# A change to a kernel

A Trainium2 kernel in raw Bass for eight cores. Each change is traced through the code before it is run; then its result is given, and at the end why.

## The inputs

From the reference program:

~~~python
D_MODEL = 2048
BATCH = 8
SEQ = 2048
DEPTH = 1
D_MIX = D_MODEL
ROPE_THETA = 10000.0
RMS_EPS = 1e-6
NEG_INF = -1e30
TINY = 1e-30
Q_BLOCK = 128
WIDTH_A = D_MIX // 2
HEAD_DIM_A = 128
N_HEADS_A = WIDTH_A // HEAD_DIM_A
N_KV_A = 2
GROUP_A = N_HEADS_A // N_KV_A
KV_A = N_KV_A * HEAD_DIM_A
CMP_BLOCK = 32
CMP_STRIDE = 16
CMP_HIDDEN = 256
SEL_BLOCK = 64
SEL_TOPK = 16
SEL_Q_CHUNK = 32
WIN_A = 512
FORCE_SCORE = 1e4
WIDTH_B = D_MIX - WIDTH_A
HEAD_DIM_B = 64
N_HEADS_B = WIDTH_B // HEAD_DIM_B
N_KV_B = 2
GROUP_B = N_HEADS_B // N_KV_B
KV_B = N_KV_B * HEAD_DIM_B
WIN_B = 128
IN_SIZES = (WIDTH_A, KV_A, KV_A, KV_A, KV_A, KV_A, KV_A, WIDTH_A, 3 * N_HEADS_A,
            WIDTH_B, KV_B, KV_B, WIDTH_B)
D_IN = 2 * WIDTH_A + 6 * KV_A + 3 * N_HEADS_A + 2 * WIDTH_B + 2 * KV_B
def setup_inputs(seed: int = 0) -> dict:
    key = jax.random.key(seed)
    ks = jax.random.split(key, 12)
    def nrm(k, shape, scale):
        return jax.random.normal(k, shape, jnp.float32) * scale
    flat_in = CMP_BLOCK * HEAD_DIM_A
    return {
        'x': nrm(ks[0], (BATCH, SEQ, D_MODEL), 1.0),
        'w_in': nrm(ks[1], (DEPTH, D_MODEL, D_IN), D_MODEL ** -0.5),
        'cmp_k_w1': nrm(ks[2], (DEPTH, flat_in, CMP_HIDDEN), flat_in ** -0.5),
        'cmp_k_w2': nrm(ks[3], (DEPTH, CMP_HIDDEN, HEAD_DIM_A), CMP_HIDDEN ** -0.5),
        'cmp_v_w1': nrm(ks[4], (DEPTH, flat_in, CMP_HIDDEN), flat_in ** -0.5),
        'cmp_v_w2': nrm(ks[5], (DEPTH, CMP_HIDDEN, HEAD_DIM_A), CMP_HIDDEN ** -0.5),
        'cmp_k_pos': nrm(ks[6], (DEPTH, CMP_BLOCK, HEAD_DIM_A), 0.1),
        'cmp_v_pos': nrm(ks[7], (DEPTH, CMP_BLOCK, HEAD_DIM_A), 0.1),
        'sinks': nrm(ks[8], (DEPTH, N_HEADS_B), 1.0),
        'w_out': nrm(ks[9], (DEPTH, D_MIX, D_MODEL), D_MIX ** -0.5),
        'norm_g': 1.0 + nrm(ks[10], (DEPTH, D_MODEL), 0.01),
        'final_g': 1.0 + nrm(ks[11], (D_MODEL,), 0.01),
    }
~~~

## The kernel

This version passes the check below. Parts that the changes do not touch are left out, as marked.

~~~python
import math
from contextlib import ExitStack
import numpy as np
import ml_dtypes
import concourse.bass as bass
import concourse.mybir as mybir
from concourse.bass_utils import run_bass_kernel_spmd
F32 = mybir.dt.float32
BF16 = mybir.dt.bfloat16
ALU = mybir.AluOpType
ACTF = mybir.ActivationFunctionType
S = 2048
D = 2048
NT = 16
NQG = 4
RMS_EPS = 1e-6
TINY = 1e-30
NEGBIG = -30000.0
def flat(ap3):
    return ap3.rearrange("p a b -> p (a b)")
def bc_mid(ap2d, n):
    a = ap2d.ap
    return bass.AP(ap2d.tensor, ap2d.offset, [list(a[0]), [0, n]] + [list(x) for x in a[1:]])
def bc_last(ap2d, n):
    a = ap2d.ap
    return bass.AP(ap2d.tensor, ap2d.offset, [list(x) for x in a] + [[0, n]])
def _consts():
# ... lines 28 to 30 left out
    def tab(d):
        inv = (np.float32(10000.0) ** (-(np.arange(0, d, 2, dtype=np.float32)) / np.float32(d))).astype(np.float32)
        ang = (pos[:, None] * inv[None, :]).astype(np.float32)
        return np.cos(ang).astype(np.float32), np.sin(ang).astype(np.float32)
    cA, sA = tab(128)
# ... lines 36 to 40 left out
    js = np.arange(32) * 64
    ov = ((cs[:, None] < js[None, :] + 64) & (cs[:, None] + 32 > js[None, :])).astype(np.float32)
    ovp = np.zeros((128, 32), np.float32)
    ovp[:127] = ov
    c["overlap"] = ovp.astype(bf)
    es = (np.arange(S)[None, :] // 64 == np.arange(32)[:, None]).astype(np.float32)
    esp = np.zeros((128, S), np.float32)
    esp[:32] = es
    c["esel"] = esp.astype(bf)
    t = np.arange(S)[:, None]
    j = np.arange(32)[None, :]
    cur = t // 64
    forced = (j == 0) | (j == cur) | (j == cur - 1)
    valid = (j * 64) <= t
    vmask = (valid & ~forced).astype(np.float32)
# ... lines 56 to 59 left out
def _tiled(w):
    return np.ascontiguousarray(w.reshape(16, 128, w.shape[1]).transpose(1, 0, 2))
# ... lines 62 to 83 left out
KC_KS_KW, VC_VS_VW, QA0, K1_V1, QA1, QB0, QB1, ZA0, ZA1, ZB0, ZB1, KB_VB, GATES = range(13)
WIDTH = [512] * 11 + [256, 24]
ROPED = (KC_KS_KW, QA0, K1_V1, QA1, QB0, QB1, KB_VB)
GATED = (ZA0, ZA1, ZB0, ZB1)
CHUNKS = {KC_KS_KW: 4, VC_VS_VW: 2, QA0: 4, K1_V1: 2, QA1: 4, QB0: 4, QB1: 4, ZA0: 4, ZA1: 4, ZB0: 4, ZB1: 4,
          KB_VB: 2, GATES: 0}
BANKS = (2, 0, 1)
LA = 4
NPX = 6
NKR = 4
NRT = 6
LB = 2
class Blk:
    pass
class Unit:
    pass
class Step:
    pass
class Order:
    def __init__(self):
        self.items = []
        self.blocks = []
        self.c = dict(n=0, j=0, r=0, rd=0, ra=0, kd=0, ka=0)
        self.bank_of = {}
        self.held = []
    def add(self, *item):
        self.items.append(item)
    def block(self, bid, tt, bank):
        c = self.c
        b = Blk()
        b.bid, b.tt, b.bank, b.w = bid, tt, bank, WIDTH[bid]
        b.prev = self.bank_of.get(bank)
        self.bank_of[bank] = b
        b.n, b.j, b.r, b.kd0, b.rd0 = c["n"], c["j"], c["r"], c["kd"], c["rd"]
        c["n"] += 1
        if bid in ROPED:
            c["r"] += 1
            c["rd"] += 1
            c["kd"] += 2 if bid == KB_VB else 1
        if bid in GATED:
            c["rd"] += 1
            c["kd"] += 1
        if bid == VC_VS_VW:
            c["ka"] += 1
        if bid in (VC_VS_VW, GATES) or bid in GATED:
            c["ra"] += 1
        if CHUNKS[bid]:
            c["j"] += 1
        b.rd, b.ra, b.kd, b.ka = c["rd"], c["ra"], c["kd"], c["ka"]
        early = bid in (KC_KS_KW, VC_VS_VW)
        b.tbank = 4 if early and b.j % 2 else 7
        b.tfree = max(0, b.j - 1) if early else b.j
        self.blocks.append(b)
        return b
    def dense(self, bid, tt):
        b = self.block(bid, tt, BANKS[self.c["n"] % 3])
        self.add("mm", b, 0, 16)
        if bid != GATES:
            self.held.append(b)
            if len(self.held) > 2:
                self.add("kt", self.held.pop(0))
    def turn(self):
        for b in self.held:
            self.add("kt", b)
        self.held = []
Q_SEL = {2: 0, 3: 1}
def steps_a(u):
    Q = u.Q
    if u.br == 0:
        return [(0, 0, 512, "cmp")]
    out = []
    if u.br == 2:
        for r in range(-4, 4):
            kt = 4 * Q + r
            if kt >= 0:
                out.append((kt, 0, (r + 5) * 128, (r + 4, "atri")) if r < 0 else (kt, r * 128, 512, (r, "tri")))
    else:
        for kt in range(0, 4 * Q + 4):
            r = kt - 4 * Q
            out.append((kt, 0, 512, None) if r < 0 else (kt, r * 128, 512, (r, "tri")))
    return out
def plan_a():
    groups = [(k, Q) for k in range(2) for Q in range(NQG)]
    longs, inside = [], {}
    for n in range(len(groups)):
        for g, br in ((0, 2), (1, 2), (2, 2), (0, 1), (3, 2), (1, 1), (2, 1), (3, 1)):
            longs.append((n, g, br))
    for i, (n, g, br) in enumerate(longs):
        if br == 1 and n + 1 < len(groups):
            inside[i + 1] = (n + 1, g, 0)
    inside[0], inside[1] = (0, 2, 0), (0, 3, 0)
    units = []
    seq = []
    def unit(n, g, br, pair):
        u = Unit()
        u.k, u.Q = groups[n]
        u.g, u.br, u.pair = g, br, pair
        u.h = 4 * u.k + g
        u.steps = []
        u.sel = (u.k * 2 + Q_SEL[u.Q]) if (br == 0 and g == 3 and u.Q >= 2) else None
        units.append(u)
        sl = steps_a(u)
        for si, (kt, lo, hi, mk) in enumerate(sl):
            s = Step()
            s.u, s.kt, s.lo, s.hi, s.mk = u, kt, lo, hi, mk
            s.first, s.last = si == 0, si == len(sl) - 1
            u.steps.append(s)
        return u
    seq += unit(0, 0, 0, 0).steps + unit(0, 1, 0, 1).steps
# ... lines 193 to 199 left out
def plan_b():
    units, steps = [], []
    for i in range(8):
        for H in range(8):
# ... lines 204 to 206 left out
            s = Step()
            s.u, s.first, s.last, s.mk = u, True, True, "band"
            u.steps = [s]
            units.append(u)
            steps.append(s)
    return units, steps
AU, ASTEP = plan_a()
NA = len(ASTEP)
BU, BSTEP = plan_b()
NU = len(AU) + len(BU)
def number(steps):
    f = mp = fin = 0
    last_of_pair = {}
    for s in steps:
        s.f = f
        f += 1
        if s.mk is not None:
            mp += 1
        s.mp = mp
        u = s.u
        if s.first:
            u.before = last_of_pair.get(u.pair)
            last_of_pair[u.pair] = u
        if s.last:
            fin += 1
            u.fin = fin
number(ASTEP + BSTEP)
def merge(o, steps, segments, us_step, la):
    t = 0.0
    ready = 0.0
    turns = []
    cur = None
    f0 = steps[0].f
    seg = None
    segs = list(segments)
    def due():
        while turns and turns[0][0] <= t:
            o.add("kt", turns.pop(0)[1])
    def piece(n):
        nonlocal cur, t, ready
        while n > 0 and (cur is not None or seg["todo"]):
            if cur is None:
                if t < ready:
                    return
                for item in seg["before"].get(seg["done"], ()):
                    o.add(*item)
                bid, tt = seg["todo"].pop(0)
                cur = [o.block(bid, tt, 2), 0]
            b, k0 = cur
            k1 = min(16, k0 + n)
            o.add("mm", b, k0, k1)
            t += (k1 - k0) * 0.22 * b.w / 512
            n -= k1 - k0
            seg["credit"] -= k1 - k0
            cur[1] = k1
            if k1 == 16:
                cur = None
                seg["done"] += 1
                ready = t + 3.0
                turns.append((t + 4.5, b))
    def flush():
        nonlocal t
        while cur is not None or seg["todo"]:
            t = max(t, ready)
            due()
            piece(16)
        for _, b in turns:
            o.add("kt", b)
        turns.clear()
    for i in range(len(steps) + la):
        if seg is not None and i > seg["last"]:
            flush()
            seg = None
        if seg is None and segs and i >= segs[0][0]:
            first, last, blocks, before = segs.pop(0)
            seg = dict(last=last, todo=list(blocks), before=before, done=0, credit=0.0,
                       rate=16.0 * len(blocks) / (last - first - 4))
        if f0 + i in TOPK_AT:
            o.add("topk", *TOPK_AT[f0 + i])
        if f0 + i in NBT_AT:
            o.add("nbt", NBT_AT[f0 + i])
        if i < len(steps):
            o.add("s", steps[i])
            t += 0.25
        due()
        if seg is not None:
            seg["credit"] += seg["rate"]
        if i >= la:
            s = steps[i - la]
            if seg is not None and seg["credit"] >= 1:
                piece(min(10, int(seg["credit"]) + 4) if s.first else min(4, int(seg["credit"])))
            o.add("v", s)
            t += us_step - 0.25
    if seg is not None:
        flush()
NBT_AT, TOPK_AT = {}, {}
for _u in AU:
    if _u.sel is not None:
        _w = [v for v in AU if v.br == 1 and v.k == _u.k and v.Q == _u.Q and v.g == 0][0]
        NBT_AT[_w.steps[0].f - 3] = _u
        for _i in range(4):
            TOPK_AT[_u.steps[0].f + LA + 2 + 3 * _i] = (_u, _i)
K1_STEP = [s for s in ASTEP if s.u.k == 1 and s.u.br != 0][0].f
def plan_order():
    o = Order()
# ... lines 312 to 350 left out
    o.turn()
    o.add("attn_a", dict(o.bank_of))
    merge(o, ASTEP, [(6, K1_STEP - 1, [(K1_V1, t) for t in range(NT)] + [(QA1, t) for t in range(NT)],
                      {17: [("load", "w_kbvb")]}),
# ... lines 355 to 360 left out
    o.add("load", "w_za1")
    o.add("attn_b", dict(o.bank_of))
    h = len(BSTEP) // 2
    merge(o, BSTEP, [(2, h - 1, [(QB1, t) for t in range(NT)], {}),
# ... lines 365 to 375 left out
ORDER = plan_order()
BLOCKS = ORDER.blocks
NB = len(BLOCKS)
def blk_of(bid, tt):
    return [b for b in BLOCKS if b.bid == bid and b.tt == tt][0]
R0, R1, QAW = "R0", "R1", "QAW"
SPACE = {KC_KS_KW: R0, VC_VS_VW: R1, QA0: QAW, K1_V1: R0, QA1: R1, KB_VB: R0, ZA0: R1, QB0: R0, QB1: R1, ZA1: R0,
         ZB0: R1, ZB1: R0}
LANDED = {KC_KS_KW: 1, VC_VS_VW: 1, QA0: 1, K1_V1: 3, QA1: 3, KB_VB: 4, ZA0: 4, QB0: 5, QB1: 5, ZA1: 6, ZB0: 6,
          ZB1: 7}
def alloc(nc, ctx):
    p = Prog()
    p.nc = nc
    def din(name, shape, dt=F32):
        return nc.dram_tensor(name, list(shape), dt, kind="ExternalInput").ap()
# ... lines 391 to 407 left out
    p.out_d = nc.dram_tensor("out", [S, D], F32, kind="ExternalOutput").ap()
    def sb(name, shape, dt):
        return ctx.enter_context(nc.sbuf_tensor(name, list(shape), dt))
    def sem(name):
        return ctx.enter_context(nc.semaphore(name))
# ... lines 413 to 419 left out
    KV = [sb(f"KV{k}", [128, 8224], BF16) for k in range(2)]
# ... lines 421 to 431 left out
    p.XO = [xo0[:, 0:2048], xo0[:, 2048:4096], xo1[:, 0:2048], xo1[:, 2048:4096]]
    p.WO.append(p.R1[:].rearrange("p (k c) -> p k c", k=16))
    p.VB = sb("VB", [128, NT, 2, 65], BF16)
    U = sb("U", [128, 8320], BF16)
# ... lines 436 to 438 left out
    p.ESEL = U[:, 5120:7168]
    p.SELB = U[:, 7168:8192].rearrange("p (s t) -> p s t", s=2)
    p.QB.append(U[:, 0:8192].rearrange("p (c t) -> p c t", c=4))
    px = sb("px", [128, NPX * 512], BF16)
    p.PX = [px[:, i * 512:(i + 1) * 512] for i in range(NPX)]
# ... lines 444 to 450 left out
    p.RT = [sb(f"rt{i}", [128, 192], F32) for i in range(NRT)]
    p.IDENT = sb("ident_s", [128, 128], BF16)
    p.GAW = sb("gaw", [128, 16, 24], BF16)
    p.GATES = sb("gates", [128, NT, 24], F32)
# ... lines 455 to 471 left out
    p.M8b = sb("m8b", [128, 8], F32)
    p.NB = sb("nb", [128, 4, 32], BF16)
    p.RD = sb("rd", [128, 8], F32)
    p.RD2 = sb("rd2", [128, 8], F32)
# ... lines 476 to 478 left out
    p.SC = [ctx.enter_context(nc.psum_tensor(f"sc{i}", [128, 1024], F32)) for i in range(1)]
    b2 = ctx.enter_context(nc.psum_tensor("bk2", [128, 512], F32))
    p.PVT = [ctx.enter_context(nc.psum_tensor(f"pvt{i}", [128, 1024], F32)) for i in range(2)]
    b7 = ctx.enter_context(nc.psum_tensor("bk7", [128, 512], F32))
    p.BK = [p.SC[0][:, 0:512], p.SC[0][:, 512:1024], b2[:], p.PVT[0][:, 0:512], p.PVT[0][:, 512:1024],
            p.PVT[1][:, 0:512], p.PVT[1][:, 512:1024], b7[:]]
    p.BKb = [b.bitcast(BF16) for b in p.BK]
    p.PVBANK = [(3, 4), (5, 6)]
    p.SCB = [p.SC[0][:], p.PVT[0][:]]
# ... lines 488 to 498 left out
    p.act_sq, p.act_ss, p.act_hb = sem("act_sq"), sem("act_ss"), sem("act_hb")
    p.act_pm, p.act_kr, p.act_kt, p.act_hid, p.act_cmp = (sem("act_pm"), sem("act_kr"), sem("act_kt"), sem("act_hid"),
                                                        sem("act_cmp"))
    p.act_p, p.act_selb, p.act_sink, p.act_s2 = sem("act_p"), sem("act_selb"), sem("act_sink"), sem("act_s2")
    p.dve_init, p.dve_rstd, p.dve_ht, p.dve_bias = sem("dve_init"), sem("dve_rstd"), sem("dve_ht"), sem("dve_bias")
    p.dve_pm, p.dve_kr, p.dve_gate = sem("dve_pm"), sem("dve_kr"), sem("dve_gate")
# ... lines 505 to 508 left out
def sync_program(p):
# ... lines 510 to 513 left out
    def rope_table(r):
        b = roped[r]
        if r >= NRT:
            e.wait_ge(p.dve_pm, roped[r - NRT].rd)
        if b.bid in (QB0, QB1, KB_VB):
            e.dma_start(out=p.RT[r % NRT][:, 0:96], in_=p.ropeB_d[b.tt]).then_inc(p.d_rt[r % NRT], 16)
        else:
            e.dma_start(out=p.RT[r % NRT][:], in_=p.ropeA_d[b.tt]).then_inc(p.d_rt[r % NRT], 16)
    e.dma_start(out=p.XIN[0], in_=xv[0]).then_inc(p.d_x[0], 16)
    e.dma_start(out=p.IDENT[:], in_=p.ident_d).then_inc(p.d_c1, 16)
    e.dma_start(out=p.GCOL[:], in_=p.gcol_d).then_inc(p.d_c1, 16)
    e.dma_start(out=p.XIN[1], in_=xv[1]).then_inc(p.d_x[1], 16)
# ... lines 526 to 530 left out
    for it in ORDER.items:
        if it[0] == "xm":
# ... lines 533 to 536 left out
            if t == 9:
# ... lines 538 to 541 left out
                for k in range(2):
                    e.dma_start(out=p.VCX[:, k, 129:161], in_=p.overlap_d).then_inc(p.d_ov, 16)
        elif it[0] == "kt":
            b = it[1]
            if b.bid in ROPED and b.r + NRT < len(roped):
                rope_table(b.r + NRT)
        elif it[0] == "attn_a":
            e.wait_ge(p.pe_hid, 4)
            e.dma_start(out=p.ESEL, in_=p.esel_d).then_inc(p.d_esel, 16)
        elif it[0] == "s":
            s = it[1]
            u = s.u
            if s.f < NA and u.br == 0 and u.g == 0 and u.Q >= 2:
                if ns:
                    e.wait_ge(p.dve_selc, ns)
# ... lines 557 to 559 left out
    for tt in range(NT):
        if tt == 0:
            e.wait_ge(p.pe_pv, NA + len(BSTEP))
        if tt == 2:
            e.wait_ge(p.pe_pm, NB)
        if tt >= 4:
            e.wait_ge(p.d_out[tt % 4], 16 * (tt // 4))
# ... lines 567 to 572 left out
    for tt in range(NT - 3, NT):
# ... lines 574 to 577 left out
def pool_program(p):
    e = p.nc.gpsimd
    LOADS = {"w0": KC_KS_KW, "w1": VC_VS_VW, "w2": QA0, "w3": K1_V1, "w4": QA1, "w_za0": ZA0, "w_qb0": QB0,
             "w_qb1": QB1, "w_za1": ZA1, "w_zb0": ZB0, "w_zb1": ZB1}
    def slab(dst, src, sem):
        for kc in range(0, 16, 8):
            e.dma_start(out=dst[:, kc:kc + 8, :], in_=src[:, kc:kc + 8, :]).then_inc(sem, 16)
    def space(bid):
        w = WIDTH[bid]
        return p.SPACE[SPACE[bid]][:, 0:16 * w].rearrange("p (k c) -> p k c", k=16)
    def load(nm):
# ... lines 589 to 624 left out
    for it in ORDER.items:
# ... lines 626 to 633 left out
        elif it[0] == "attn_a":
# ... lines 635 to 637 left out
            e.wait_ge(p.pe_hid, 4)
            e.memset(p.SELB, 0.0).then_inc(p.pool_selb, 1)
        elif it[0] == "s":
            s = it[1]
            if s.mk is None:
                continue
            e.wait_ge(p.act_p, s.f + 1)
            if s.mk == "band":
                px4 = p.PXB[s.f % 3].rearrange("p (b c) -> p b c", b=8)
                n = 4 if s.u.H else 2
                old = px4[:, 0:8:2, :] if s.u.H else px4[:, 2:8:4, :]
                own = px4[:, 1:8:2, :]
                e.affine_select(out=old, in_=old, pattern=[[0, n], [-1, 128]], compare_op=ALU.is_ge, fill=0.0,
                                base=-1, channel_multiplier=1)
                e.affine_select(out=own, in_=own, pattern=[[0, 4], [1, 128]], compare_op=ALU.is_ge, fill=0.0,
                                base=0, channel_multiplier=-1).then_inc(p.pool_m, 1)
                continue
            px = p.PX[s.f % NPX]
            if s.mk == "cmp":
                e.affine_select(out=px[0:127, 0:512], in_=px[0:127, 0:512], pattern=[[1, 512]],
                                compare_op=ALU.is_ge, fill=0.0, base=512 * s.u.Q - 31, channel_multiplier=-16
                                ).then_inc(p.pool_m, 1)
                continue
            c, kind = s.mk
            part = px[:, c * 128:(c + 1) * 128]
            if kind == "tri":
                e.affine_select(out=part, in_=part, pattern=[[1, 128]], compare_op=ALU.is_ge, fill=0.0, base=0,
                                channel_multiplier=-1).then_inc(p.pool_m, 1)
            else:
                e.affine_select(out=part, in_=part, pattern=[[-1, 128]], compare_op=ALU.is_ge, fill=0.0, base=-1,
                                channel_multiplier=1).then_inc(p.pool_m, 1)
def w_of(p, bid):
    if bid == GATES:
        return p.GAW[:], p.d_ga, 16
    w = WIDTH[bid]
    return (p.SPACE[SPACE[bid]][:, 0:16 * w].rearrange("p (k c) -> p k c", k=16), p.d_w[SPACE[bid]], 32 * LANDED[bid])
def pe_program(p):
    e = p.nc.tensor
    e.wait_ge(p.d_c1, 32)
    n_kt = 0
    n_nbt = 0
    def prep(t):
        e.wait_ge(p.act_hb, t + 1)
        for half in range(2):
            if t >= 1:
                e.wait_ge(p.dve_ht, 2 * t - 1 + half)
            for kc in range(half * 8, half * 8 + 8):
                i = e.transpose(out=p.BKb[5 + half][:, (kc % 8) * 128:(kc % 8 + 1) * 128],
                                in_=p.HB[t % 2][:, kc * 128:(kc + 1) * 128], identity=p.IDENT[:])
            i.then_inc(p.pe_tr, 1)
    def matmuls(b, k0, k1):
        w_, landed, count = w_of(p, b.bid)
        if k0 == 0:
            if b.tt == 0:
                e.wait_ge(landed, count)
            e.wait_ge(p.dve_ht, 2 * b.tt + 2)
            if b.prev is not None:
                e.wait_ge(p.dve_pm, b.prev.rd)
                e.wait_ge(p.act_pm, b.prev.ra)
        for kc in range(k0, k1):
            i = e.matmul(p.BK[b.bank][:, 0:b.w], lhsT=p.HT[:, kc, b.tt * 128:(b.tt + 1) * 128], rhs=w_[:, kc, :],
                         start=(kc == 0), stop=(kc == 15))
        if k1 == 16:
            i.then_inc(p.pe_pm, 1)
    def turn(b):
        e.wait_ge(p.dve_kr, b.kd)
        e.wait_ge(p.act_kr, b.ka)
        e.wait_ge(p.act_kt, b.tfree)
        e.wait_ge(p.act_selb, n_nbt)
        for c in range(CHUNKS[b.bid]):
            i = e.transpose(out=p.BKb[b.tbank][:, c * 128:(c + 1) * 128], in_=p.KR[b.j % NKR][:, c * 128:(c + 1) * 128],
                            identity=p.IDENT[:])
        i.then_inc(p.pe_kt, 1)
    def hidden(v):
        e.wait_ge(p.d_w[(R0, R1)[v]], 64)
        e.wait_ge(p.act_kt, blk_of(VC_VS_VW, NT - 1).j + 1)
        e.wait_ge(p.pool_pos, 4)
        e.wait_ge(p.dve_ht, 32)
        w1 = (p.R0, p.R1)[v][:].rearrange("p (l j) -> p l j", l=32)
        for jc in range(2):
            out = p.BK[3 + 2 * v + jc][:, 0:258].rearrange("p (h c) -> p h c", h=2)
            for l in range(32):
                a, m = divmod(l, 16)
                i = e.matmul(out, lhsT=w1[:, l, jc * 128:(jc + 1) * 128], rhs=p.CX[v][:, :, m, a:a + 129],
                             start=(l == 0), stop=(l == 31))
            i.then_inc(p.pe_hid, 1)
    def compressed(v):
        e.wait_ge(p.d_w2, 32)
        e.wait_ge(p.act_hid, 2 * v + 2)
        if v == 0:
            out = p.BK[3][:, 0:254].rearrange("p (h c) -> p h c", h=2)
            for jc in range(2):
                i = e.matmul(out, lhsT=p.W2[:, 0, jc, :], rhs=p.HID[:, 0, jc, :, :], start=(jc == 0), stop=(jc == 1))
# ... lines 731 to 736 left out
    def scores_a(s):
        u = s.u
        bank = p.BK[s.f % 2]
        qs = p.QYA[:, u.h, u.Q * 512 + s.lo:u.Q * 512 + s.hi]
        if s.first:
            e.wait_ge(p.act_kt, blk_of((QA0, QA1)[u.k], 4 * u.Q + 3).j + 1)
        if s.f >= 2:
            e.wait_ge(p.act_p, s.f - 1)
        if u.br == 0:
            i = e.matmul(bank[0:127, 0:512], lhsT=p.KCT[:, u.k, 0:127], rhs=qs, start=True, stop=True)
        else:
            b0 = s.lo + 128 if s.kt >= 4 * u.Q else s.lo
            biased = u.br == 1 and u.Q >= 2 and b0 < s.hi
            if biased and s.first:
                e.wait_ge(p.d_esel, 16)
                e.wait_ge(p.act_selb, 2 * u.k + Q_SEL[u.Q] + 1)
            i = e.matmul(bank[:, s.lo:s.hi], lhsT=p.KA[u.k][:, u.br - 1, s.kt * 128:(s.kt + 1) * 128], rhs=qs,
                         start=True, stop=not biased, skip_group_check=True)
            if biased:
                i = e.matmul(bank[:, b0:s.hi], lhsT=p.ESEL[:, s.kt * 128:(s.kt + 1) * 128],
                             rhs=p.SELB[:, Q_SEL[u.Q], b0:s.hi], start=False, stop=True, skip_group_check=True)
        i.then_inc(p.pe_s, 1)
    def values_a(s):
        u = s.u
        px = p.PX[s.f % NPX]
        e.wait_ge(p.act_p, s.f + 1)
        if s.mk is not None:
            e.wait_ge(p.pool_m, s.mp)
        if s.first:
            u.clear = [True, True]
            if u.before is not None:
                e.wait_ge(p.dve_pvfree, u.before.fin)
            if u.br != 0 and u.k == 0:
                e.wait_ge(p.act_pm, blk_of(VC_VS_VW, NT - 1).ra)
            elif u.br != 0:
                e.wait_ge(p.dve_pm, blk_of(K1_V1, NT - 1).rd)
        rows = 127 if u.br == 0 else 128
        vv = (p.VCX[0:127, u.k, 0:161], p.VS[u.k][:, s.kt, :], p.VW[u.k][:, s.kt, :])[u.br]
        for c in range(s.lo // 128, s.hi // 128):
            half = c // 2
            bank = p.BK[p.PVBANK[u.pair][half]]
            i = e.matmul(bank[:, (c % 2) * 256:(c % 2) * 256 + vv.shape[-1]],
                         lhsT=px[0:rows, c * 128:(c + 1) * 128], rhs=vv, start=u.clear[half], stop=False,
                         skip_group_check=True)
            u.clear[half] = False
        i.then_inc(p.pe_pv, 1)
    def left_out(u):
        e.wait_ge(p.dve_nb, 4 * u.sel + 4)
        e.wait_ge(p.act_selb, u.sel)
        e.wait_ge(p.act_kt, n_kt)
        for c in range(4):
            i = e.transpose(out=p.BKb[7][0:32, c * 128:(c + 1) * 128], in_=p.NB[:, c, :], identity=p.IDENT[:])
        i.then_inc(p.pe_nbt, 1)
    def scores_b(s):
        u = s.u
        e.wait_ge(p.act_p, s.f - 1)
        e.wait_ge(p.act_kt, blk_of((QB0, QB1)[u.i // 4], 2 * u.H + 1).j + 1)
        sc = p.SCB[s.f % 2]
        q = p.QB[u.i // 4][:, u.i % 4, u.H * 256:(u.H + 1) * 256]
        for kt, c0, q0, n in ((2 * u.H - 1, 0, 0, 128), (2 * u.H, 128, 0, 256), (2 * u.H + 1, 384, 128, 128)):
            if kt < 0:
                continue
            for h in range(2):
                r = slice(64 * h, 64 * h + 64)
                i = e.matmul(sc[:, h * 512 + c0:h * 512 + c0 + n], lhsT=p.KB[r, u.kvb, kt * 128:(kt + 1) * 128],
                             rhs=q[r, q0:q0 + n], start=True, stop=True, skip_group_check=True)
        i.then_inc(p.pe_s, 1)
    def values_b(s):
        u = s.u
        px = p.PXB[s.f % 3]
        e.wait_ge(p.pool_m, s.mp)
        e.wait_ge(p.dve_pvfree, u.before.fin)
        bank = p.BK[5 + u.pair]
        clear = True
        for h in range(2):
            for t in range(2):
                for own in range(2):
                    kt = 2 * u.H + t - 1 + own
                    if kt < 0:
                        continue
                    c = h * 512 + (2 * t + own) * 128
                    i = e.matmul(bank[:, (2 * h + t) * 65:(2 * h + t + 1) * 65], lhsT=px[:, c:c + 128],
                                 rhs=p.VB[:, kt, u.kvb, 0:65], start=clear, stop=False, skip_group_check=True)
                    clear = False
        i.then_inc(p.pe_pv, 1)
    for it in ORDER.items:
# ... lines 823 to 825 left out
        elif kind == "mm":
            matmuls(it[1], it[2], it[3])
        elif kind == "kt":
            turn(it[1])
            n_kt += 1
        elif kind == "hid":
            hidden(it[1])
        elif kind == "cout":
            compressed(it[1])
        elif kind == "attn_a":
            e.wait_ge(p.dve_pm, max(it[1][0].rd, it[1][1].rd))
            e.wait_ge(p.act_pm, max(it[1][0].ra, it[1][1].ra))
            e.wait_ge(p.act_cmp, 2)
            e.wait_ge(p.d_ov, 32)
        elif kind == "attn_b":
            e.wait_ge(p.dve_pm, max(it[1][0].rd, it[1][1].rd))
            e.wait_ge(p.act_pm, max(it[1][0].ra, it[1][1].ra))
            e.wait_ge(p.dve_pvfree, len(AU))
        elif kind == "s":
            if it[1].f < NA:
                scores_a(it[1])
            else:
                scores_b(it[1])
        elif kind == "v":
            if it[1].f < NA:
                values_a(it[1])
            else:
                values_b(it[1])
        elif kind == "nbt":
            left_out(it[1])
            n_nbt += 1
    e.wait_ge(p.dve_pvfree, NU)
    m = 0
    for tt in range(NT):
        e.wait_ge(p.act_kt, n_kt if tt == NT - 1 else n_kt - 1)
        for blk in (3, 0, 1, 2):
            if tt == 0:
                if blk == 3:
                    e.wait_ge(p.d_w[R1], 32 * 7)
                else:
                    e.wait_ge(p.d_wo[blk], 32)
            if m >= 4:
                e.wait_ge(p.dve_add, m - 3)
            for c in range(16):
                y = p.QYA[:, c, :] if c < 8 else p.QB[c // 4 - 2][:, c % 4, :]
                i = e.matmul(p.BK[3 + m % 4][:, 0:512], lhsT=y[:, tt * 128:(tt + 1) * 128],
                             rhs=p.WO[blk][:, c, :], start=(c == 0), stop=(c == 15))
            i.then_inc(p.pe_o, 1)
            m += 1
def act_program(p):
    e = p.nc.scalar
    e.wait_ge(p.dve_init, 8)
    e.activation(out=p.BIAS[:, 0:1], in_=p.EPS_T[:, 0:1], func=ACTF.Sqrt)
    def squares(t):
        e.wait_ge(p.d_x[t % 3], 16 * (t // 3 + 1))
        e.wait_ge(p.act_sq, t)
        e.activation(out=p.JUNK, in_=p.XIN[t % 3], func=ACTF.Square, accum_out=p.SS[:, t:t + 1]).then_inc(p.act_sq, 1)
        e.wait_ge(p.act_sq, t + 1)
        e.activation(out=p.SS[:, t:t + 1], in_=p.SS[:, t:t + 1], func=ACTF.Sqrt, scale=1.0 / D,
                     bias=p.EPS_T[:, 0:1]).then_inc(p.act_ss, 1)
    def normalise(t):
        e.wait_ge(p.dve_rstd, t + 1)
        if t >= 2:
            e.wait_ge(p.pe_tr, 2 * t - 2)
        e.mul(out=p.HB[t % 2], in_=p.XIN[t % 3], mul=p.RSTD[:, t:t + 1]).then_inc(p.act_hb, 1)
    def post(b):
        pm = p.BK[b.bank]
        if b.bid == VC_VS_VW:
            e.wait_ge(p.pe_pm, b.n + 1)
            if b.j >= NKR:
                e.wait_ge(p.pe_kt, b.j - NKR + 1)
            e.copy(out=p.KR[b.j % NKR][:, 0:256], in_=pm[:, 0:256]).then_inc(p.act_kr, 1)
            e.copy(out=p.VS[0][:, b.tt, 0:128], in_=pm[:, 256:384])
            e.copy(out=p.VW[0][:, b.tt, 0:128], in_=pm[:, 384:512]).then_inc(p.act_pm, 1)
        elif b.bid == GATES:
            e.wait_ge(p.pe_pm, b.n + 1)
            e.activation(out=p.GATES[:, b.tt, :], in_=pm[:, 0:24], func=ACTF.Tanh, scale=0.5).then_inc(p.act_pm, 1)
        elif b.bid in GATED:
            e.wait_ge(p.pe_pm, b.n + 1)
            e.wait_ge(p.dve_kr, b.kd0)
            e.activation(out=p.TA, in_=pm[:, 0:512], func=ACTF.Tanh, scale=0.5).then_inc(p.act_pm, 1)
    def turned(b):
        ts_ = slice(b.tt * 128, (b.tt + 1) * 128)
        src = p.BKb[b.tbank]
        e.wait_ge(p.pe_kt, b.j + 1)
        four = src[:, 0:512].rearrange("p (c t) -> p c t", c=4)
        if b.bid in (KC_KS_KW, VC_VS_VW):
            v = 0 if b.bid == KC_KS_KW else 1
            i = e.copy(out=p.CX[v][:, :, :, b.tt * 8:b.tt * 8 + 8],
                       in_=src[:, 0:256].rearrange("p (h c m) -> p h m c", h=2, c=8))
            if v == 0:
                i = e.copy(out=p.KA[0][:, :, ts_], in_=four[:, 2:4, :])
        elif b.bid == K1_V1:
            i = e.copy(out=p.KA[1][:, :, ts_], in_=four[:, 0:2, :])
        elif b.bid == KB_VB:
            i = e.copy(out=p.KB[:, :, ts_], in_=four[:, 0:2, :])
        elif b.bid in (QA0, ZA0):
            i = e.copy(out=p.QYA[:, 0:4, ts_], in_=four)
        elif b.bid in (QA1, ZA1):
            i = e.copy(out=p.QYA[:, 4:8, ts_], in_=four)
        else:
            i = e.copy(out=p.QB[0 if b.bid in (QB0, ZB0) else 1][:, :, ts_], in_=four)
        i.then_inc(p.act_kt, 1)
    for it in ORDER.items:
        kind = it[0]
        if kind == "xs":
            squares(it[1])
        elif kind == "xm":
            normalise(it[1])
        elif kind == "mm" and it[3] == 16:
            post(it[1])
        elif kind == "kt":
            turned(it[1])
        elif kind == "hid":
            v = it[1]
# ... lines 941 to 945 left out
        elif kind == "cout":
            e.wait_ge(p.pe_cout, it[1] + 1)
            if it[1] == 0:
                e.copy(out=p.KCT[:, :, 0:127], in_=p.BK[3][:, 0:254].rearrange("p (h c) -> p h c", h=2)
                       ).then_inc(p.act_cmp, 1)
            else:
                e.copy(out=p.VCX[0:127, :, 0:128], in_=p.BK[5][0:127, 0:256].rearrange("p (h d) -> p h d", h=2)
                       ).then_inc(p.act_cmp, 1)
        elif kind == "attn_a":
            e.wait_ge(p.d_c2, 48)
            e.activation(out=p.ESINK[:], in_=p.ESINK[:], func=ACTF.Exp).then_inc(p.act_sink, 1)
        elif kind == "s":
            s = it[1]
            e.wait_ge(p.pe_s, s.f + 1)
            if s.f < NPX:
                e.wait_ge(p.pe_cout, 2)
            elif s.f < NA:
                e.wait_ge(p.pe_pv, s.f - NPX + 1)
            else:
                e.wait_ge(p.pe_pv, max(NA, s.f - 2))
            if s.f < NA:
                rows = 127 if s.u.br == 0 else 128
                e.activation(out=p.PX[s.f % NPX][0:rows, s.lo:s.hi], in_=p.BK[s.f % 2][0:rows, s.lo:s.hi],
                             func=ACTF.Exp, scale=1.0 / math.sqrt(128.0)).then_inc(p.act_p, 1)
            else:
                c0 = 0 if s.u.H else 128
                e.activation(out=p.PXB[s.f % 3].rearrange("p (e c) -> p e c", e=2)[:, :, c0:512],
                             in_=p.SCB[s.f % 2].rearrange("p (e c) -> p e c", e=2)[:, :, c0:512], func=ACTF.Exp,
                             scale=0.125).then_inc(p.act_p, 1)
        elif kind == "nbt":
            u = it[1]
            e.wait_ge(p.pe_nbt, u.sel + 1)
            e.wait_ge(p.pool_selb, 1)
            e.copy(out=p.SELB[0:32, Q_SEL[u.Q], :], in_=p.BKb[7][0:32, 0:512]).then_inc(p.act_selb, 1)
    for tt in range(NT):
        e.wait_ge(p.dve_add, 4 * tt + 4)
        if tt >= 1:
            e.wait_ge(p.act_s2, 2 * tt)
        e.activation(out=p.JUNK, in_=p.XO[tt % 4], func=ACTF.Square, accum_out=p.SS2[:, tt:tt + 1]
                     ).then_inc(p.act_s2, 1)
        e.wait_ge(p.act_s2, 2 * tt + 1)
        e.activation(out=p.SS2[:, tt:tt + 1], in_=p.SS2[:, tt:tt + 1], func=ACTF.Sqrt, scale=1.0 / D,
                     bias=p.EPS_T[:, 0:1]).then_inc(p.act_s2, 1)
def dve_program(p):
    e = p.nc.vector
    e.memset(p.EPS_T[:], RMS_EPS).then_inc(p.dve_init, 1)
    e.memset(p.SS[:], 0.0).then_inc(p.dve_init, 1)
    e.memset(p.SS2[:], 0.0).then_inc(p.dve_init, 1)
    e.memset(p.VS[0][:, :, 128:129], 1.0).then_inc(p.dve_init, 1)
    e.memset(p.VW[0][:, :, 128:129], 1.0).then_inc(p.dve_init, 1)
    e.memset(p.VB[:, :, :, 64:65], 1.0).then_inc(p.dve_init, 1)
    e.memset(p.VCX[:], 0.0).then_inc(p.dve_init, 1)
    e.wait_ge(p.dve_init, 7)
    e.memset(p.VCX[:, :, 128:129], 1.0).then_inc(p.dve_init, 1)
    e.wait_ge(p.d_c1, 32)
    n_kr = 0
    nf = 0
    ns = 0
    nu = 0
    def rope(b, c0, nh, d, outs, copies=()):
        nonlocal n_kr
        hd = d // 2
        rt = p.RT[b.r % NRT]
        cos, nsin, psin = rt[:, 0:hd], rt[:, hd:2 * hd], rt[:, 2 * hd:3 * hd]
        w = nh * d
        ps = p.BK[b.bank][:, c0:c0 + w]
        ps3 = ps.rearrange("p (h d) -> p h d", h=nh)
        ta = p.TA[:, 0:w].rearrange("p (h d) -> p h d", h=nh)
# ... lines 1014 to 1027 left out
    def post(b):
        nonlocal n_kr
        if b.bid in ROPED:
            kr = p.KR[b.j % NKR]
            e.wait_ge(p.pe_pm, b.n + 1)
            e.wait_ge(p.d_rt[b.r % NRT], 16 * (b.r // NRT + 1))
            pm = p.BK[b.bank]
            if b.bid == K1_V1:
                if b.tt == 0:
# ... lines 1037 to 1047 left out
        elif b.bid in GATED:
            ts_ = slice(b.tt * 128, (b.tt + 1) * 128)
            o = {ZA0: p.QYA[:, 0:4, ts_], ZA1: p.QYA[:, 4:8, ts_], ZB0: p.QB[0][:, :, ts_], ZB1: p.QB[1][:, :, ts_]}[b.bid]
            e.wait_ge(p.act_pm, b.ra)
            e.scalar_tensor_tensor(out=p.TB, in0=p.TA, scalar=1.0, in1=p.BK[b.bank][:, 0:512], op0=ALU.add,
                                   op1=ALU.mult).then_inc(p.dve_pm, 1)
            e.wait_ge(p.dve_pm, b.rd)
# ... lines 1055 to 1061 left out
    def finish_a(u):
        nonlocal nf, ns
        pv4 = p.PVT[u.pair][:].rearrange("p (t c) -> p t c", t=4)
        e.wait_ge(p.pe_pv, u.steps[-1].f + 1)
        e.wait_ge(p.dve_fin, nf)
        e.tensor_scalar(out=p.RD[:, 0:4], in0=pv4[:, :, 128], scalar1=TINY, scalar2=None, op0=ALU.max).then_inc(p.dve_fin, 1)
        e.wait_ge(p.dve_fin, nf + 1)
        e.reciprocal(out=p.RD2[:, 0:4], in_=p.RD[:, 0:4]).then_inc(p.dve_fin, 1)
# ... lines 1070 to 1075 left out
        rd = bc_last(p.RD2[:, 0:4], 32)
        psel = u.br == 0 and u.Q >= 2
        if u.br == 0:
            i = e.tensor_tensor(out=p.ACC[u.g], in0=pv4[:, :, 0:128], in1=gw, op=ALU.mult)
            if not psel:
                i.then_inc(p.dve_pvfree, 1)
                e.wait_ge(p.dve_pvfree, u.fin)
# ... lines 1083 to 1092 left out
        else:
# ... lines 1094 to 1100 left out
            nf += 1
        if u.sel is not None:
            ns += 1
            e.wait_ge(p.d_selc, 16 * ns)
# ... lines 1105 to 1110 left out
    def search(u, i):
        nonlocal nf
        e.wait_ge(p.dve_fin, nf)
        e.max(out=p.M8[:], in_=p.SCO[:, i, :]).then_inc(p.dve_fin, 1)
        e.wait_ge(p.dve_fin, nf + 1)
        e.match_replace(out=p.SC2[:], in_to_replace=p.M8[:], in_values=p.SCO[:, i, :], imm_value=-2.0
                        ).then_inc(p.dve_fin, 1)
        e.wait_ge(p.dve_fin, nf + 2)
        e.max(out=p.M8b[:], in_=p.SC2[:]).then_inc(p.dve_fin, 1)
        e.wait_ge(p.dve_fin, nf + 3)
        nf += 3
        if u.sel >= 1:
            e.wait_ge(p.pe_nbt, u.sel)
        e.tensor_scalar(out=p.NB[:, i, :], in0=p.SCO[:, i, :], scalar1=p.M8b[:, 7:8], scalar2=NEGBIG,
                        op0=ALU.is_lt, op1=ALU.mult).then_inc(p.dve_nb, 1)
        e.wait_ge(p.dve_nb, 4 * u.sel + i + 1)
    def finish_b(u):
        nonlocal nf
        pvb = p.BK[5 + u.pair][:, 0:260].rearrange("p (e t c) -> p e t c", e=2, t=2)
        e.wait_ge(p.pe_pv, u.steps[-1].f + 1)
# ... lines 1131 to 1140 left out
    for it in ORDER.items:
# ... lines 1142 to 1146 left out
        elif kind == "prep":
            t = it[1]
            for half in range(2):
                e.wait_ge(p.pe_tr, 2 * t + half + 1)
                e.tensor_tensor(out=p.HT[:, half * 8:half * 8 + 8, t * 128:(t + 1) * 128],
                                in0=p.BKb[5 + half].rearrange("p (k t) -> p k t", k=8),
                                in1=bc_last(p.GCOL[:, half * 8:half * 8 + 8], 128), op=ALU.mult).then_inc(p.dve_ht, 1)
        elif kind == "mm" and it[3] == 16:
            post(it[1])
        elif kind == "hid":
# ... lines 1157 to 1166 left out
        elif kind == "attn_b":
            e.wait_ge(p.act_sink, 1)
        if kind == "v" and it[1].last:
            if it[1].f < NA:
                finish_a(it[1].u)
# ... lines 1172 to 1177 left out
    for tt in range(NT):
# ... lines 1179 to 1193 left out
def build():
    nc = bass.Bass("TRN2", target_bir_lowering=False)
    ctx = ExitStack()
    p = alloc(nc, ctx)
    sync_program(p)
    pool_program(p)
    pe_program(p)
    act_program(p)
    dve_program(p)
    return nc, ctx
def make_in_maps(x, w_in, cmp_k_w1, cmp_k_w2, cmp_v_w1, cmp_v_w2, cmp_k_pos, cmp_v_pos,
# ... lines 1205 to 1208 left out
    def w1(w):
        return np.asarray(w[0], np.float32).reshape(32, 128, 256).transpose(1, 0, 2)
    def w2(w):
        return np.asarray(w[0], np.float32).reshape(2, 128, 128).transpose(1, 0, 2)
    shared = {
# ... lines 1214 to 1217 left out
        "pos_t": np.ascontiguousarray(np.stack([np.asarray(cmp_k_pos[0], np.float32).T,
                                                np.asarray(cmp_v_pos[0], np.float32).T])),
        "sinks_bc": np.ascontiguousarray(np.broadcast_to(np.asarray(sinks[0], np.float32)[None, :], (128, 16))),
        "g_col": np.ascontiguousarray(np.asarray(norm_g[0], np.float32).reshape(16, 128).T),
        "fg_bc": np.ascontiguousarray(np.broadcast_to(np.asarray(final_g, np.float32).reshape(1, 16, 128), (128, 16, 128))),
# ... lines 1223 to 1230 left out
def kernel(**inputs):
    inputs = {k: np.asarray(v) for k, v in inputs.items()}
    in_maps = make_in_maps(**inputs)
    nc, ctx = build()
    with ctx:
        res = run_bass_kernel_spmd(nc, in_maps, core_ids=list(range(8)))
    outs = [np.asarray(r["out"], np.float32) for r in res.results]
    return np.stack(outs, axis=0)
~~~

## The check

Each version is built for the chip and then run in the instruction-level simulator with its race detector on. The run must end, and the outputs must be finite and agree with the reference within bounds. A version can fail by a data race, a semaphore race, a deadlock, NaN or inf, wrong values, a read of memory that it has not written, or a refusal by the build. The simulator fills memory that was never written with NaN and refuses most reads of bytes that still belong to an earlier tile. The race detector takes semaphore waits and drains, with what follows from them, as order. Queue order serves between TensorE's matmuls and transposes, except in the row-tile case below; on another engine it does not order a compute instruction's write after an earlier compute instruction's read, whatever the distance. It also counts as data races, when nothing orders them, two engines on one PSUM bank and 32-partition quadrant, reads included; two matmuls from different row tiles of one tiling mode into one bank and quadrant; and two Pool instructions in which different Q7 cores both read or both write the same 16 partitions, the cores being counted from each operand's start partition. A wait on an engine's compute instruction covers its earlier compute instructions. Most reads of SBUF or PSUM bytes last written under another tensor's name are refused, padding included.

## Change 1, to the kernel above

~~~diff
--- before.py
+++ after.py
@@ -105,14 +105,19 @@
         self.blocks = []
         self.c = dict(n=0, j=0, r=0, rd=0, ra=0, kd=0, ka=0)
         self.bank_of = {}
+        self.turned_in = {}
+        self.nbt_in = {}
+        self.n_nbt = 0
         self.held = []
     def add(self, *item):
         self.items.append(item)
-    def block(self, bid, tt, bank):
+    def block(self, bid, tt, bank, own=False):
         c = self.c
         b = Blk()
-        b.bid, b.tt, b.bank, b.w = bid, tt, bank, WIDTH[bid]
+        b.bid, b.tt, b.bank, b.w, b.own = bid, tt, bank, WIDTH[bid], own
         b.prev = self.bank_of.get(bank)
+        b.kt0 = b.prev.j + 1 if b.prev is not None and b.prev.own else self.turned_in.get(bank, 0)
+        b.nbt0 = self.nbt_in.get(bank, 0)
         self.bank_of[bank] = b
         b.n, b.j, b.r, b.kd0, b.rd0 = c["n"], c["j"], c["r"], c["kd"], c["rd"]
         c["n"] += 1
@@ -131,8 +136,10 @@
             c["j"] += 1
         b.rd, b.ra, b.kd, b.ka = c["rd"], c["ra"], c["kd"], c["ka"]
         early = bid in (KC_KS_KW, VC_VS_VW)
-        b.tbank = 4 if early and b.j % 2 else 7
-        b.tfree = max(0, b.j - 1) if early else b.j
+        b.tbank = bank if own else 4 if early and b.j % 2 else 7
+        b.tfree = 0 if own else max(0, b.j - 1) if early else b.j
+        if not own:
+            self.turned_in[b.tbank] = c["j"]
         self.blocks.append(b)
         return b
     def dense(self, bid, tt):
@@ -233,25 +240,36 @@
 number(ASTEP + BSTEP)
 def merge(o, steps, segments, us_step, la):
     t = 0.0
-    ready = 0.0
+    ready = {2: 0.0, 7: 0.0}
     turns = []
+    side = 0
     cur = None
     f0 = steps[0].f
     seg = None
     segs = list(segments)
-    def due():
-        while turns and turns[0][0] <= t:
+    def due(at_once=False):
+        while turns and (at_once or turns[0][0] <= t):
             o.add("kt", turns.pop(0)[1])
+    def left_out(u):
+        due(True)
+        bank = 2 if cur is None or cur[0].bank == 7 else 7
+        o.n_nbt += 1
+        last = o.bank_of[bank]
+        o.add("nbt", u, bank, max(last.j + 1 if last.own else 0, o.turned_in.get(bank, 0)))
+        o.nbt_in[bank] = o.n_nbt
     def piece(n):
-        nonlocal cur, t, ready
+        nonlocal cur, t, side
         while n > 0 and (cur is not None or seg["todo"]):
             if cur is None:
-                if t < ready:
+                bank = (2, 7)[side]
+                if t < ready[bank]:
                     return
+                due()
                 for item in seg["before"].get(seg["done"], ()):
                     o.add(*item)
                 bid, tt = seg["todo"].pop(0)
-                cur = [o.block(bid, tt, 2), 0]
+                cur = [o.block(bid, tt, bank, True), 0]
+                side = 1 - side
             b, k0 = cur
             k1 = min(16, k0 + n)
             o.add("mm", b, k0, k1)
@@ -262,17 +280,15 @@
             if k1 == 16:
                 cur = None
                 seg["done"] += 1
-                ready = t + 3.0
-                turns.append((t + 4.5, b))
+                turns.append((t + 3.5, b))
+                ready[b.bank] = t + 4.7
     def flush():
         nonlocal t
         while cur is not None or seg["todo"]:
-            t = max(t, ready)
+            t = max(t, ready[(2, 7)[side]])
             due()
             piece(16)
-        for _, b in turns:
-            o.add("kt", b)
-        turns.clear()
+        due(True)
     for i in range(len(steps) + la):
         if seg is not None and i > seg["last"]:
             flush()
@@ -284,7 +300,7 @@
         if f0 + i in TOPK_AT:
             o.add("topk", *TOPK_AT[f0 + i])
         if f0 + i in NBT_AT:
-            o.add("nbt", NBT_AT[f0 + i])
+            left_out(NBT_AT[f0 + i])
         if i < len(steps):
             o.add("s", steps[i])
             t += 0.25
@@ -675,7 +691,6 @@
     e = p.nc.tensor
     e.wait_ge(p.d_c1, 32)
     n_kt = 0
-    n_nbt = 0
     def prep(t):
         e.wait_ge(p.act_hb, t + 1)
         for half in range(2):
@@ -691,9 +706,13 @@
             if b.tt == 0:
                 e.wait_ge(landed, count)
             e.wait_ge(p.dve_ht, 2 * b.tt + 2)
-            if b.prev is not None:
+            if b.prev is not None and not b.prev.own:
                 e.wait_ge(p.dve_pm, b.prev.rd)
                 e.wait_ge(p.act_pm, b.prev.ra)
+            if b.kt0:
+                e.wait_ge(p.act_kt, b.kt0)
+            if b.nbt0:
+                e.wait_ge(p.act_selb, b.nbt0)
         for kc in range(k0, k1):
             i = e.matmul(p.BK[b.bank][:, 0:b.w], lhsT=p.HT[:, kc, b.tt * 128:(b.tt + 1) * 128], rhs=w_[:, kc, :],
                          start=(kc == 0), stop=(kc == 15))
@@ -703,7 +722,6 @@
         e.wait_ge(p.dve_kr, b.kd)
         e.wait_ge(p.act_kr, b.ka)
         e.wait_ge(p.act_kt, b.tfree)
-        e.wait_ge(p.act_selb, n_nbt)
         for c in range(CHUNKS[b.bid]):
             i = e.transpose(out=p.BKb[b.tbank][:, c * 128:(c + 1) * 128], in_=p.KR[b.j % NKR][:, c * 128:(c + 1) * 128],
                             identity=p.IDENT[:])
@@ -780,12 +798,11 @@
                          skip_group_check=True)
             u.clear[half] = False
         i.then_inc(p.pe_pv, 1)
-    def left_out(u):
+    def left_out(u, bank, turned):
         e.wait_ge(p.dve_nb, 4 * u.sel + 4)
-        e.wait_ge(p.act_selb, u.sel)
-        e.wait_ge(p.act_kt, n_kt)
+        e.wait_ge(p.act_kt, turned)
         for c in range(4):
-            i = e.transpose(out=p.BKb[7][0:32, c * 128:(c + 1) * 128], in_=p.NB[:, c, :], identity=p.IDENT[:])
+            i = e.transpose(out=p.BKb[bank][0:32, c * 128:(c + 1) * 128], in_=p.NB[:, c, :], identity=p.IDENT[:])
         i.then_inc(p.pe_nbt, 1)
     def scores_b(s):
         u = s.u
@@ -852,8 +869,7 @@
             else:
                 values_b(it[1])
         elif kind == "nbt":
-            left_out(it[1])
-            n_nbt += 1
+            left_out(it[1], it[2], it[3])
     e.wait_ge(p.dve_pvfree, NU)
     m = 0
     for tt in range(NT):
@@ -976,7 +992,7 @@
             u = it[1]
             e.wait_ge(p.pe_nbt, u.sel + 1)
             e.wait_ge(p.pool_selb, 1)
-            e.copy(out=p.SELB[0:32, Q_SEL[u.Q], :], in_=p.BKb[7][0:32, 0:512]).then_inc(p.act_selb, 1)
+            e.copy(out=p.SELB[0:32, Q_SEL[u.Q], :], in_=p.BKb[it[2]][0:32, 0:512]).then_inc(p.act_selb, 1)
     for tt in range(NT):
         e.wait_ge(p.dve_add, 4 * tt + 4)
         if tt >= 1:
~~~

### Trace

1. The diff, hunk by hunk.
 - `Order.__init__` and `block`: add `turned_in`, `nbt_in`, `n_nbt`, `own`, `b.kt0` and `b.nbt0`. An own block has `tbank = bank` and `tfree = 0`.
 - `merge`: `ready` is kept per bank (2 and 7) and `side` alternates. A new planner `left_out` picks a bank. `piece` creates own blocks, and turns fall due 3.5 after the matmuls' end, with ready at 4.7.
 - `flush` ends with `due(True)`, and the nbt item carries a bank and a count.
 - `matmuls`: the `dve_pm`/`act_pm` waits remain only for a non-own `prev`. Waits on `act_kt` (kt0) and `act_selb` (nbt0) are added.
 - `turn`: loses `act_selb, n_nbt`.
 - PE `left_out`: loses `act_selb, u.sel` and waits `act_kt, turned`. It writes `BKb[bank]`.
 - ACT's nbt copy reads `BKb[it[2]]`.

2. Are banks 2 and 7 free during both merges? `scores_a` uses `p.BK[s.f % 2]`, banks 0 and 1, and PVBANK is 3 to 6. `scores_b` uses SCB, banks 0, 1, 3 and 4, and `values_b` uses `5 + u.pair`, 5 or 6. The output loop uses `3 + m % 4`, 3 to 6. Apart from the own blocks, their turns and the nbt items, banks 2 and 7 have no other user there. A block is at most 512 fp32 columns, one 2 KiB bank, and its bf16 turn covers 512 columns, half of that bank.

3. First own block, bank 2. `prev` is the last dense block there, not own, so the old `dve_pm`/`act_pm` waits stay. `turned_in.get(2, 0)` is 0, since dense turns go to 4 or 7. The second own block takes bank 7: `prev` is None, so kt0 is `turned_in[7]`, the value of `c["j"]` after the last non-own block whose tbank is 7. `o.turn()` before `attn_a` has emitted all held kt items, so ACT can reach that count, and PE's write to bank 7 follows ACT's last read of it.

4. Third own block, bank 2 again. kt0 is `prev.j + 1`. Can PE wait for a turn it has not yet issued? If the first block ends at t = 10, its turn is due at 13.5 and bank 2 is ready at 14.7. `piece` returns while `t < ready[bank]`, then runs `due()`, which pops every turn up to t. The list is in block order with rising times, so the turn precedes the new matmul item. In `flush`, t is raised to `ready` first, with the same result. The last trip ends in `due(True)`, so nothing is left over. No cycle arises here.

5. Does `act_kt >= prev.j + 1` mean that number of turned blocks in order? `turns` is a FIFO and `held` is emptied before the merge, so kt order equals j order. All own blocks in the printed segments have nonzero CHUNKS. The count is exact.

6. The turn now overwrites the bank from which the block's own results were read. For GATED, ACT's Tanh read increments `act_pm`, DVE waits on it, reads the bank into TB, waits `dve_pm, b.rd`, and then makes KR. `turn` waits `dve_kr, b.kd`, which covers both reads. For ROPED, the final sum into KR needs the products already taken from PSUM.

7. K1_V1 and KB_VB also copy V from the same bank. Could such a copy follow the `dve_kr` increment and meet the transposes? The body of `rope` and the K1_V1 branch are left out. The printed signature `rope(b, c0, nh, d, outs, copies=())` takes copies into the function, and the counters give one `dve_pm` per block, used in `values_a` as the sign that V is in place. The printed lines show no copy after KR, but the closing line itself is not visible. This remains a residual risk.

8. The dropped `dve_pm` wait before an own successor: `act_kt` at `prev.j + 1` follows ACT's copy, which waited `pe_kt`, whose transposes waited `dve_kr`. A wait on an engine's compute instruction covers its earlier compute instructions, so DVE's and ACT's reads of the old block are behind it, subject to step 7.

9. KR has four slots. A bank's next block starts only after its previous kt item, so at most two blocks are unturned. RT has six slots, and its refill is requested at kt. Neither runs out. TA is guarded by `dve_kr, b.kd0` in ACT's `post`.

10. The nbt item. `due(True)` emits all pending turns first. With `cur` in bank 2 the choice is 7, otherwise 2, so a half-accumulated bank is never hit. Its wait is `last.j + 1`, so the last block's readers there are finished. The first nbt comes at group k = 0, Q = 2, long after step 6, when own blocks have used both banks; `o.bank_of[7]` exists by then.

11. `act_selb, u.sel` is gone. Could the second nbt overwrite a bank that ACT still reads for the first? Between them PE runs br 1 scores, whose first step at kt = 0 has `b0 = 0 < 512`, so `biased` holds and PE waits `act_selb, 2 * u.k + Q_SEL[u.Q] + 1`: 1, 2, then 3. That closes it for nbts 2, 3 and 4. NB reuse is still held by `pe_nbt, u.sel` in `search`.

12. A block after an nbt in its bank: `nbt0` records the number of that nbt, and PE waits `act_selb` for it before the first matmul. The turn into that bank comes later still, so removing `n_nbt` from `turn` opens nothing for own blocks. A dense block between the merges would turn into bank 7 without an `act_selb` wait. The left-out part of `plan_order` hides whether one exists; the br 1 score wait would already cover it.

13. Values in a reused bank: the Trainium skill's PSUM page says that a 2-byte transpose clears the written bits and overwrites. The next block's kc = 0 matmul has `start=True`, so no old sum is added. The transposes have unit step and even runs, so each element lands at its own address. The nbt writes only rows 0:32, and ACT reads just those rows and the 512 columns written. `BKb` is a bitcast of the same tensor, so no foreign name appears.

14. Cross-engine order: every added PE wait names an ACT item that stands earlier in ORDER, and ACT, DVE and PE walk the same list. At the end `n_kt` is still counted for `act_kt`, and only the last turn, token tile 15, may be pending before tt = 15. The `before` load at done = 17 is emitted once, after 17 blocks, as its key says.

15. Weighing: bank reuse, turn order, nbt placement and accumulation all close on printed lines. The riskiest new access is the transpose into a block's own matmul bank. It is closed by `e.wait_ge(p.dve_kr, b.kd)`, with the V copies of step 7 not fully visible. The forecast is a pass.

Verdict before the run: it passes the check (chance of passing: 83 in 100).

### Result

The version passed the check.

## Why change 1 passed

A near version deadlocked:

~~~text
DeadlockException: Deadlock detected!
simulate(): machine quiescent with 5 timeline(s) still parked — deadlock:
  Core 0: PE waits for ACT, ACT waits for PE.
  Core 0: PE is stuck at I-9946 (EventSemaphore, just before kernel.py:716): act_kt (Sem145) is 129 and must be >= 130. ACT I-16032 (TensorCopy, kernel.py:942) would add 1, but comes 4 instructions after I-16028, where ACT is stuck; 62 more instructions would add to it.
  Core 0: ACT is stuck at I-16028 (EventSemaphore, just before kernel.py:987): pe_s (Sem136) is 583 and must be >= 584. PE I-9967 (Matmult, kernel.py:817) would add 1, but comes 21 instructions after I-9946, where PE is stuck; 56 more instructions would add to it.
[cut]
~~~

From that version to this one:

~~~diff
--- before.py
+++ after.py
@@ -265,4 +265,5 @@
                 if t < ready[bank]:
                     return
+                due()
                 for item in seg["before"].get(seg["done"], ()):
                     o.add(*item)
~~~

The easiest place to break was the new wait `e.wait_ge(p.act_kt, b.kt0)`. It is safe only if the previous block's "kt" item stands before the new block's "mm" item in the order, because PE and ACT both walk that list. That rule comes from the code.

In `piece` the bare `due()` after the `t < ready[bank]` test ensures it: a bank is ready at `t + 4.7` and its turn is due at `t + 3.5`, so any turn of that bank is emitted first.

The near version lacks exactly that line. The `due()` in the step loop runs before `piece`, and one call of up to 10 matmuls can advance t by as much as 9 × 0.22 = 1.98 before it starts a new block, more than the 1.2 between due and ready. A new block can then start within the call while the turn is still unlisted.

Its message fits: PE holds at `act_kt` 129, needing 130, just before line 716, which by the hunk headers is the matmul in `matmuls`, where the kt0 wait is the only one on `act_kt`. ACT, stuck for `pe_s` 584, has the copy that would add to `act_kt` 4 instructions later. The score matmul comes 21 instructions after PE's wait. Counting `steps_a` gives 576 A steps, so step 583 is in the B merge, where every step is first and up to 10 matmuls may go in one piece.

On a chip. No chip run of this version is shown, and a pass in the simulator leaves that open.

The trace in hindsight. The forecast was right. Step 4 decided it: it asked whether PE can wait for a turn not yet issued, and closed that with the `due()` after the ready test. It did not say why the step loop's own `due()` is too early; the near version's deadlock shows it.



Steps 6 and 7 leaned on left-out lines of `rope` and `post`. The pass settles for the checker that no V copy races with the transposes into the block's own bank. Step 12 left open whether dense blocks stand between the merges; the pass shows no fault from it. No second fault was named.

To carry over. When a planner emits one list that several engines walk, and a new wait counts an item of that list, check that the item is listed before the wait on every path, including when planned time advances inside a loop after the last flush of due items.
